# A change to a kernel

A Trainium2 kernel in raw Bass. Each change is traced through the code before it is run; then its result is given, and at the end why.

## The inputs

From the reference program:

~~~python
D_MODEL = 1024
BATCH = 1
SEQ = 256
DEPTH = 1
SSM_EXPAND = 1
D_INNER = SSM_EXPAND * D_MODEL
SSM_HEAD_DIM = 64
SSM_HEADS = D_INNER // SSM_HEAD_DIM
SSM_GROUPS = 4
D_STATE = 128
CONV_K = 4
CONV_DIM = D_INNER + 2 * SSM_GROUPS * D_STATE
SSD_CHUNK = 128
DT_MIN = 1e-3
DT_MAX = 1e-1
NSA_HEAD_DIM = 64
NSA_HEADS = D_MODEL // NSA_HEAD_DIM
NSA_GROUPS = 4
NSA_REP = NSA_HEADS // NSA_GROUPS
NSA_WIDTH = NSA_HEADS * NSA_HEAD_DIM
NSA_KV_WIDTH = NSA_GROUPS * NSA_HEAD_DIM
CMP_BLOCK = 32
CMP_STRIDE = 16
CMP_HIDDEN = 2 * NSA_HEAD_DIM
SEL_BLOCK = 64
SEL_TOPN = 8
WINDOW = 256
Q_BLOCK = 64
N_EXPERTS = 32
TOP_K = 4
D_EXPERT = D_MODEL
SWIGLU_ALPHA = 1.702
SWIGLU_LIMIT = 7.0
NORM_EPS = 1e-5
IN_WIDTHS = (
    D_INNER,
    CONV_DIM,
    SSM_HEADS,
    NSA_WIDTH,
    NSA_KV_WIDTH, NSA_KV_WIDTH,
    NSA_KV_WIDTH, NSA_KV_WIDTH,
    NSA_KV_WIDTH, NSA_KV_WIDTH,
    3 * NSA_HEADS,
    2 * D_MODEL,
)
IN_DIM = int(sum(IN_WIDTHS))
~~~

The reference program's inputs, by name, type and shape:

~~~text
x: float32 [1, 256, 1024]
mix_norm_w: float32 [1, 1024]
w_in: float32 [1, 1024, 7744]
conv_w: float32 [1, 4, 2048]
conv_b: float32 [1, 2048]
dt_bias: float32 [1, 16]
a_log: float32 [1, 16]
d_skip: float32 [1, 16]
ssm_norm_w: float32 [1, 1024]
cmp_pos_k: float32 [1, 32, 64]
cmp_w1_k: float32 [1, 2048, 128]
cmp_w2_k: float32 [1, 128, 64]
cmp_pos_v: float32 [1, 32, 64]
cmp_w1_v: float32 [1, 2048, 128]
cmp_w2_v: float32 [1, 128, 64]
w_branch_ssm: float32 [1, 1024, 1024]
w_branch_nsa: float32 [1, 1024, 1024]
w_out: float32 [1, 1024, 1024]
ffn_norm_w: float32 [1, 1024]
router_w: float32 [1, 1024, 32]
router_b: float32 [1, 32]
w_gate_up: float32 [1, 32, 1024, 2048]
b_gate_up: float32 [1, 32, 2048]
w_down: float32 [1, 32, 1024, 1024]
b_down: float32 [1, 32, 1024]
final_norm_w: float32 [1024]
~~~

## The kernel

This version passes the check below. Parts that the changes do not touch are left out, as marked.

~~~python
from contextlib import ExitStack
import concourse.bass as bass
from concourse import mybir
F32 = mybir.dt.float32
I32 = mybir.dt.int32
U32 = mybir.dt.uint32
F32R = mybir.dt.float32r
ALU = mybir.AluOpType
ACT = mybir.ActivationFunctionType
AX = mybir.AxisListType
P = 128
D = 1024
SEQ = 256
T = SEQ // P
KT = D // P
HEADS = 16
GROUPS = 4
REP = HEADS // GROUPS
DH = 64
CMP_BLOCK, CMP_STRIDE = 32, 16
NCMP = (SEQ - CMP_BLOCK) // CMP_STRIDE + 1
EXPERTS = 32
TOPK = 4
EPS = 1e-5
NEG = -1e30
CAP = 64
RING = 12
UNITS_E = 12
SLOTS = 17
SHARED = 2 * UNITS_E - SLOTS
STREAM = 4
SPLITS = 3
SLOT = 2048
OFF_Z, OFF_XBC, OFF_DT, OFF_Q = 0, 1024, 3072, 3088
OFF_KC, OFF_VC, OFF_KS, OFF_VS, OFF_KW, OFF_VW = 4112, 4368, 4624, 4880, 5136, 5392
OFF_NG, OFF_MG = 5648, 5696
UNITS = ([("xbc", m) for m in range(8)] + [("small", 0), ("kc", 0), ("vc", 0), ("ks", 0), ("kw", 0),
# ... lines 38 to 40 left out
NU = len(UNITS)
SPLIT_UNITS = [u for u, (kind, _) in enumerate(UNITS) if kind not in ("w1k", "w1v")]
POOL_UNITS = [u for n, u in enumerate(SPLIT_UNITS) if UNITS[u][0] in ("mg", "bs")]
# ... lines 44 to 46 left out
    def unit(kind, m=0):
        out.extend([("H", u[(kind, m)]), ("P", u[(kind, m)])])
# ... lines 49 to 121 left out
TOKENS = token_order()
def hybrid_block(nc, x, mix_norm_w, w_in, conv_w, conv_b, dt_bias, a_log, d_skip, ssm_norm_w,
# ... lines 124 to 126 left out
    with ExitStack() as ctx:
        def sb(name, shape, dt=F32):
            return ctx.enter_context(nc.sbuf_tensor(name, shape, dt))
        def sem(name):
            return ctx.enter_context(nc.semaphore(name))
        def part(t, off, *dims):
            n = 1
            for d in dims:
                n *= d
            names = "abcde"[:len(dims)]
            rank = len(t.shape) - 1
            flat = t[:] if rank == 1 else t[:].rearrange(
                "p " + " ".join("wxyz"[:rank]) + " -> p (" + " ".join("wxyz"[:rank]) + ")")
            v = flat[:, off:off + n]
            if len(dims) == 1:
                return v
            return v.rearrange("p (" + " ".join(names) + ") -> p " + " ".join(names),
                               **{c: d for c, d in zip(names[1:], dims[1:])})
        def at_place(name, shape, place, dt=F32R):
            return nc.alloc_sbuf_tensor_at(name, shape, dt, offset=place)
        ring_at = -(-nc.sbuf_base // 32) * 32
        ring = sb("ring", [P, RING, SLOT])
        X = sb("X", [P, T, D])
        ht_at = -(-nc.sbuf_base // 32) * 32
        HT = sb("HT", [P, KT, SEQ])
        XC = sb("XC", [P, 16, SEQ])
        yv_at = -(-nc.sbuf_base // 32) * 32
        YV = sb("YV", [P, 8, SEQ])
        zs_at = -(-nc.sbuf_base // 32) * 32
        ZS = sb("ZS", [P, 8, SEQ])
        XDT = sb("XDT", [P, 3 * D])
        st_at = -(-nc.sbuf_base // 32) * 32
        ST = sb("ST", [P, D])
        E = sb("E", [P, 2, 512])
        GM = sb("GM", [P, 2, P])
        ec_at = -(-nc.sbuf_base // 32) * 32
        EC = sb("EC", [P, 2, 512])
        CTE = sb("CTE", [P, 2, 512])
        QT = sb("QT", [P, 8, SEQ])
        KD = sb("KD", [P, 2, GROUPS, SEQ])
        th_at = -(-nc.sbuf_base // 32) * 32
        TH = sb("TH", [P, 2, 512])
        VT = sb("VT", [P, 2, T, 256])
        PR = sb("PR", [P, P])
        PC = sb("PC", [P, P])
        PH = sb("PH", [P, 96])
        IDN = sb("IDN", [P, P])
        UPP = sb("UPP", [P, P])
        UST = sb("UST", [P, P])
        ONE = sb("ONE", [P, P])
        CM = sb("CM", [P, 256])
        CMC = sb("CMC", [P, T, 16])
        IOI = sb("IOI", [P, P], I32)
        IOT = sb("IOT", [P, P])
        EIO = sb("EIO", [P, EXPERTS])
        TH3 = sb("TH3", [P, 3])
        HM = sb("HM", [P, 8])
        W2K = sb("W2K", [P, 2, DH])
        W2V = sb("W2V", [P, DH])
        DTB = sb("DTB", [P, HEADS])
        ALG = sb("ALG", [P, HEADS])
        DCOL = sb("DCOL", [P, 8])
        RB = sb("RB", [P, EXPERTS])
        SM = sb("SM", [P, T, 64])
        DT = sb("DT", [P, 8, T, HEADS])
        ADT = sb("ADT", [P, T, HEADS])
        CS = sb("CS", [P, T, HEADS])
        DE = sb("DE", [P, HEADS])
        NG = sb("NG", [P, T, 48])
        ss = sb("ss", [P, 8])
        HID = sb("HID", [P, 2, GROUPS, 16])
        BDK = sb("BDK", [P, GROUPS, 2, 16])
        AMX = sb("AMX", [P, 3, 4, 4])
        slot_at = [ring_at + 4 * SLOT * i for i in range(RING)]
        HTL = at_place("HTL", [P, KT, SEQ], slot_at[STREAM])
        OTL = at_place("OTL", [P, KT, SEQ], slot_at[STREAM + 1])
        WH = [at_place(f"WH{i}", [P, SLOT], slot_at[STREAM + 2 + i]) for i in range(SPLITS)]
        WL = [at_place(f"WL{i}", [P, SLOT], slot_at[STREAM + 2 + SPLITS + i]) for i in range(SPLITS)]
        HTH = at_place("HTH", [P, KT, SEQ], ht_at)
        OTH = at_place("OTH", [P, KT, SEQ], zs_at)
        YSH = at_place("YSH", [P, KT, SEQ], ec_at)
        YSL = at_place("YSL", [P, KT, SEQ], yv_at)
        HTHF, HTLF, OTHF, YSHF = [t[:].bitcast(F32) for t in (HTH, HTL, OTH, YSH)]
        WHF = [t[:].bitcast(F32) for t in WH]
# ... lines 211 to 222 left out
        def slot_of(s, j):
            return j if s == 0 or j < SHARED else UNITS_E + j - SHARED
        VBD = part(ST, 0, 2, 8, DH)
        PCS = part(E, 0, T, HEADS, 16)
        PCT = part(E, 512, T, 2, P)
        CSR = part(EC, 512, 512)
        BTK = part(ZS, 0, GROUPS, P)
        HIDT = part(ST, 0, 5, P)
        KCP = EC[:].rearrange("p h (m j) -> p h m j", j=8)
        VCP = CTE[:].rearrange("p h (m j) -> p h m j", j=8)
        CST = part(GM, 0, 6, T, HEADS)
        RW_ = part(GM, 0, KT, EXPERTS)
        HVR = part(CTE, 0, 2, 2, REP, 16)
        KC2 = part(ZS, 0, GROUPS, SEQ)
        VC2 = part(ZS, 1024, GROUPS, SEQ)
        HN = part(ZS, 0, T, D)
        OT = part(ZS, 0, 8, SEQ)
        GA = part(XC, 0, T, 2048)
        SQ = EC
        SP = [part(XDT, 0, 2, 2, 256), part(XDT, 1024, 2, 2, 256), part(TH, 0, 2, 2, 256)]
        PTS = part(XDT, 2048, 2, 512)
        MG = GA[:, :, 0:D]
        H2 = part(XC, 0, T, D)
        H2T = part(XC, 2048, KT, SEQ)
        WFF = part(YV, 0, D)
        WFN = part(YV, 1024, D)
        BGU = part(KD, 0, 2048)
        XTS = part(ZS, 0, KT, 2, CAP)
        SGA = part(ZS, 1024, 512)
        GBU = part(ZS, 1536, 512)
        LBU = part(HT, 0, 512)
        ABU = part(HT, 512, 512)
        ATS = part(HT, 1024, 4, P)
        YSB = part(HT, 1536, 512)
        CTS = part(QT, 0, 2, T, P)
        SPR = part(QT, 512, T, 2, CAP)
        CPR = part(QT, 768, T, 2, P)
        OHE = part(QT, 1280, 2, CAP)
        C2 = part(QT, 1408, 2, T, 2)
        SLT = part(QT, 1424, T, EXPERTS)
        CWP = part(QT, 1488, T, 2, CAP)
        CW = CWP[:, :, 0, 0:EXPERTS]
        MSK = part(QT, 1744, T, EXPERTS)
        MFAR = part(XDT, 768, T, EXPERTS)
        junk = part(XDT, 832, 4)
        LG = part(QT, 1808, T, EXPERTS)
# ... lines 269 to 271 left out
        RT = part(XDT, 512, 16, T, 8)
        SQX = part(XC, 2048, T, D)
        RJ = part(ring, 0, T, D)
        IX8 = sb("IX8", [P, T, 8], U32)
        RCI = sb("RCI", [P, 1], I32)
        psum = ctx.enter_context(nc.psum_tensor("psum", [P, 8, 512], F32))
        ring_full = [sem(f"ring_full{i}") for i in range(STREAM)]
        slot_full = [sem(f"slot_full{i}") for i in range(SLOTS)]
        unit_done = sem("unit_done")
        x_in = [sem(f"x_in{t}") for t in range(T)]
        wl_pool = sem("wl_pool")
        proj_free = [sem(f"proj_free{i}") for i in range(3)]
        (rows_in, small_in, late_in, const_done, dve_own, act_own, pool_own, hn_ready, ht_full,
         ht_act, par_full, par_ready, hv_done, th_ready, th_used, xd_done, dt_e, dt_w, dt_l, adt_ready,
         s1_full, cs_ready, de_ready, xt_full, xdt_ready, bt_ready, xde_ready, a_full, csb_read,
         gm_ready, e_exp, ecs_done, m_done, cte_done, y_full, y_read, st_full, st_ready, csr_full,
         csr_ready, kcp_ready, hid_act, hid_full, hid_t3, hid_th, hid_ready, hvr_ready, k2_full,
         k2_ready, v2_full, v2_ready, gy_ready, sq_ready, gn_full, rb_ready, yn_ready, cs_full, cs_sub,
         cs_exp, cp_ready, cp_full, cp_read, sc_full, nm_ready, ex_done, w_ready, p_ready, pt_full,
         pt_act, pt_dve, pv_full, pv_read, mg_ready, mt_full, mt_ready, x2_ready, ss_ready, sq_root,
         h2_ready, h2t_full, h2t_act, h2t_dve, rt_full, lg_ready, mx_ready, te_ready, msk_ready,
         rk_full, slot_ready, round_ready, cwt_full, final_in, norm_ready, stored, prep_done, xte_full,
         xte_ready, gu_read, ct_full, ct_ready, y_ready, o_full, o_read, g_ready, sig_ready, act_ready,
         at_full, at_ready, zero_ready, cw_ready, gn_read, sq2_ready, bd_in, spr_ready, wh_ready,
         wl_ready, ys_high, ys_ready, ht_low, mt_low, ot_high) = [sem(n) for n in (
            "rows_in small_in late_in const_done dve_own act_own pool_own hn_ready ht_full ht_act "
            "par_full par_ready hv_done th_ready th_used xd_done dt_e dt_w dt_l adt_ready s1_full "
            "cs_ready de_ready xt_full xdt_ready bt_ready xde_ready a_full csb_read gm_ready e_exp "
            "ecs_done m_done cte_done y_full y_read st_full st_ready csr_full csr_ready kcp_ready "
            "hid_act hid_full hid_t3 hid_th hid_ready hvr_ready k2_full k2_ready v2_full v2_ready "
            "gy_ready sq_ready gn_full rb_ready yn_ready cs_full cs_sub cs_exp cp_ready cp_full cp_read "
            "sc_full nm_ready ex_done w_ready p_ready pt_full pt_act pt_dve pv_full pv_read mg_ready "
            "mt_full mt_ready x2_ready ss_ready sq_root h2_ready h2t_full h2t_act h2t_dve rt_full "
            "lg_ready mx_ready te_ready msk_ready rk_full slot_ready round_ready cwt_full final_in "
            "norm_ready stored prep_done xte_full xte_ready gu_read ct_full ct_ready y_ready o_full "
            "o_read g_ready sig_ready act_ready at_full at_ready zero_ready cw_ready gn_read sq2_ready "
            "bd_in spr_ready wh_ready wl_ready ys_high ys_ready ht_low mt_low ot_high").split()]
        loads = {u: 2 if UNITS[u][0] == "small" else 1 for u in range(NU)}
        full_at, slot_total = {}, [0] * STREAM
        for u in range(NU):
            slot_total[u % STREAM] += 16 * loads[u]
            full_at[u] = slot_total[u % STREAM]
        bank_of, freed, uses = {}, {}, [0] * 3
        n = 0
        for u, (kind, _) in enumerate(UNITS):
            if kind in ("w1k", "w1v"):
                continue
            bank_of[u], freed[u] = n % 3, uses[n % 3]
            uses[n % 3] += 1
            n += 1
        def slot_view(u, *dims):
            return part(ring, (u % STREAM) * SLOT, *dims)
        def bank(b, *dims, off=0):
            n = 1
            for d in dims:
                n *= d
            v = psum[:, b, off:off + n]
            if len(dims) == 1:
                return v
            names = "abcde"[:len(dims)]
            return v.rearrange("p (" + " ".join(names) + ") -> p " + " ".join(names),
                               **{c: d for c, d in zip(names[1:], dims[1:])})
        at_unit = {x: n for n, x in enumerate(UNITS)}
        def taken(eng, kind, m=0):
            u = at_unit[(kind, m)]
            eng.wait_ge(proj_free[bank_of[u]], freed[u] + 1)
        def low_ready(eng, i):
            u = SPLIT_UNITS[i]
            done = [w for w in SPLIT_UNITS[:i + 1] if (w in POOL_UNITS) == (u in POOL_UNITS)]
            eng.wait_ge(wl_pool if u in POOL_UNITS else wl_ready, len(done))
        class Own:
            def __init__(self, eng, s):
                self.eng, self.s, self.n = eng, s, 0
            def mark(self, ins):
                self.n += 1
                ins.then_inc(self.s, 1)
            def settle(self):
                self.eng.wait_ge(self.s, self.n)
        EX2 = EXPERTS // 2
        PAIR = 2 * UNITS_E
        def slot_loads(i, s, j):
            return i * 32 + 16 * (s + 1) if j < SHARED else i * 16 + 16
        def rounds(eng):
            eng.wait_ge(round_ready, 1)
            r = eng.value_load(RCI[0:1, 0:1], min_val=1, max_val=4)
            return r
        block = ctx.enter_context(nc.Block())
        @block.sync
        def _(sp):
# ... lines 361 to 363 left out
            def w_cols(w, c0, n):
                return w[0, :, c0:c0 + n].rearrange("(k p) n -> p k n", p=P)
            first = {"z": OFF_Z, "xbc": OFF_XBC, "q": OFF_Q, "kc": OFF_KC, "vc": OFF_VC, "ks": OFF_KS,
                     "vs": OFF_VS, "kw": OFF_KW, "vw": OFF_VW, "mg": OFF_MG}
            for u, (kind, m) in enumerate(UNITS):
                if u == 2:
                    sp.dma_start(DTB[:], dt_bias[0].partition_broadcast(P)).then_inc(small_in, 16)
# ... lines 371 to 389 left out
                elif kind in ("w1k", "w1v"):
                    w1 = cmp_w1_k if kind == "w1k" else cmp_w1_v
                    sp.dma_start(slot_view(u, 16, P), w1[0].rearrange("(k p) n -> p k n", p=P)).then_inc(full, 16)
                else:
                    w = {"bs": w_branch_ssm, "bn": w_branch_nsa, "wo": w_out}.get(kind, w_in)
                    sp.dma_start(slot_view(u, KT, 256), w_cols(w, first.get(kind, 0) + 256 * m, 256)
                                 ).then_inc(full, 16)
            def load(e, s, j):
                dst = places[slot_of(s, j)]
                if j < 8:
                    src = w_gate_up[0, e, P * j:P * j + P, :].rearrange("(k p) n -> p k n", p=P)
                    dst = dst.rearrange("p (k n) -> p k n", k=1)
                else:
                    src = w_down[0, e, 256 * (j - 8):256 * (j - 8) + 256, :].rearrange("(k p) n -> p k n", p=P)
                    dst = dst.rearrange("p (k n) -> p k n", k=2)
                sp.dma_start(dst, src).then_inc(slot_full[slot_of(s, j)], 16)
            for u in range(SLOTS):
                if u < 3:
# ... lines 408 to 431 left out
            for t in range(T):
                sp.wait_ge(norm_ready, t + 1)
                sp.dma_start(out[0, P * t:P * t + P], RJ[:, t]).then_inc(stored, 16)
            sp.wait_ge(stored, 16 * T)
        @block.gpsimd
        def _(pool):
# ... lines 438 to 480 left out
            for kind, k in TOKENS:
                if kind == "W" and k in POOL_UNITS:
                    i = SPLIT_UNITS.index(k)
                    pool.wait_ge(wh_ready, i + 1)
                    g.tensor_tensor(WL[i % SPLITS][:], slot_view(k, SLOT), WHF[i % SPLITS], ALU.subtract
                                    ).then_inc(wl_pool, 1)
# ... lines 487 to 528 left out
            own.settle()
            pool.sem_inc(zero_ready, 1)
        @block.tensor
        def _(pe):
            mm = nc.tensor.matmul
            def tr(o, i):
                return nc.tensor.transpose(o, i, IDN[:, :])
            pe.wait_ge(const_done, 1)
            pe.wait_ge(rows_in, 16 * 6)
            tr(bank(4, P), PR[:]).then_inc(par_full, 1)
            for b in range(4):
                for kk in range(2):
                    for t in range(T):
                        if b == 0 and kk == 0:
                            pe.wait_ge(hn_ready, t + 1)
                        ins = tr(bank(b, 2, T, P)[:, kk, t], HN[:, t, P * (2 * b + kk):P * (2 * b + kk + 1)])
                ins.then_inc(ht_full, 1)
            pe.wait_ge(const_done, 2)
            def half_unit(u, half):
                kind, m = UNITS[u]
                b = bank_of[u]
                if half == 0:
                    if freed[u]:
                        pe.wait_ge(proj_free[b], freed[u])
                    if u == 0:
                        pe.wait_ge(ht_low, 1)
                    if kind == "bs" and m == 0:
                        pe.wait_ge(ys_ready, 1)
                    if kind == "bn" and m == 0:
                        pe.wait_ge(pv_read, 16)
                feature_major = kind in ("xbc", "kc", "vc", "ks", "kw", "q", "z")
                high, low = {"bs": (YSH, YSL), "bn": (OTH, OTL)}.get(kind, (HTH, HTL))
                rows = slice(P * half, P * half + P)
                nco = 64 if kind == "small" else 256
                i = SPLIT_UNITS.index(u)
                wh, wl = part(WH[i % SPLITS], 0, KT, nco), part(WL[i % SPLITS], 0, KT, nco)
                if half == 0:
                    pe.wait_ge(wh_ready, i + 1)
                for n, (w, src) in enumerate(((wh, high), (wh, low), (wl, high))):
                    if n == 2 and half == 0:
                        low_ready(pe, i)
                    for k in range(KT):
                        if half == 0 and n < 2 and k % 2 == 0 and u == 0:
                            pe.wait_ge((ht_act, ht_low)[n], k // 2 + 1)
                        if half == 0 and n < 2 and k % 2 == 0 and u == at_unit[("wo", 0)]:
                            pe.wait_ge((mt_ready, mt_low)[n], k // 2 + 1)
                        if feature_major:
                            ins = mm(bank(b, 2, SEQ)[:, half], w[:, k, rows], src[:, k, :],
                                     start=(n == 0 and k == 0), stop=(n == 2 and k == KT - 1))
                        else:
                            ins = mm(bank(b, 2, nco)[:, half], src[:, k, rows], w[:, k, :],
                                     start=(n == 0 and k == 0), stop=(n == 2 and k == KT - 1))
                if half == 1:
                    ins.then_inc(unit_done, 1)
            for kind, k in TOKENS:
                if kind == "H":
# ... lines 585 to 593 left out
                elif kind == "XT":
                    c, half = k // 2, k % 2
                    if k in (1, 3):
                        pe.wait_ge(xdt_ready, k)
                    if k == 2:
                        pe.wait_ge(bt_ready, 1)
                    for j in range(4):
                        ins = tr(bank(5, 4, P)[:, j], XC[:, 4 * half + j, P * c:P * c + P])
                    ins.then_inc(xt_full, 1)
                elif kind == "BT":
# ... lines 604 to 607 left out
                elif kind == "HID":
                    pe.wait_ge(kcp_ready, 4)
                    for kv in ("w1k", "w1v"):
                        pe.wait_ge(ring_full[at_unit[(kv, 0)] % STREAM], full_at[at_unit[(kv, 0)]])
                    for j in range(16):
                        for kv, src in ((0, KCP), (1, VCP)):
# ... lines 614 to 618 left out
                elif kind == "HT":
                    pe.wait_ge(hid_act, 1)
                    tr(bank(7, P, off=P), HIDT[:, 4]).then_inc(hid_full, 1)
                elif kind == "K2":
                    pe.wait_ge(hid_ready, 1)
# ... lines 624 to 791 left out
            ins.then_inc(rt_full, 1)
            pe.wait_ge(msk_ready, 1)
            mm(bank(3, EXPERTS), UST[:], MSK[:, 0], start=True, stop=True)
            mm(bank(3, EXPERTS, off=32), ONE[:], MSK[:, 0], start=True, stop=False)
            mm(bank(3, EXPERTS, off=32), UST[:], MSK[:, 1], start=False, stop=True)
            mm(bank(3, EXPERTS, off=64), ONE[:], MSK[:, 0], start=True, stop=False)
            mm(bank(3, EXPERTS, off=64), ONE[:], MSK[:, 1], start=False, stop=True).then_inc(rk_full, 1)
            pe.wait_ge(cw_ready, 1)
            for t in range(T):
                ins = tr(bank(4, T, P)[:, t], CWP[:, t].rearrange("p a b -> p (a b)"))
            ins.then_inc(cwt_full, 1)
            def gather():
                for k in range(KT):
                    for t in range(T):
                        ins = mm(bank(5 + k // 4, P, off=P * (k % 4)), H2[:, t, P * k:P * k + P],
                                 SPR[:, t].rearrange("p a b -> p (a b)"), start=(t == 0), stop=(t == T - 1))
                ins.then_inc(xte_full, 1)
            def combine(n, s):
                pe.wait_ge(o_read, n * 2 + 1)
                for t in range(T):
                    for h in range(2):
                        r = slice(64 * h, 64 * h + 64)
                        ins = mm(psum[:, 3 + 2 * t + h, :], CTS[r, 1 - s, t], YSB[r, :], start=True, stop=True)
                    ins.then_inc(o_full, 1)
            r = rounds(pe)
            with pe.Fori(0, r * EX2) as i:
                for s in range(2):
                    n = i * 2 + s
                    if s == 0:
                        pe.wait_ge(spr_ready, i + 1)
                        pe.wait_ge(o_read, n * 2 + 1)
                        gather()
                        pe.wait_ge(prep_done, i + 1)
                    pe.wait_ge(gu_read, n + 1)
                    for c in range(4):
# ... lines 827 to 865 left out
        def _(act):
# ... lines 867 to 874 left out
                at += nrow
            act.wait_ge(x_in[0], 16)
            a(part(YV, 0, D), X[:, 0], ACT.Square, accum_out=ss[:, 0:1]).then_inc(ss_ready, 1)
            act.wait_ge(dve_own, 1)
            a(ss[:, 2:4], ss[:, 0:2], ACT.Sqrt).then_inc(sq_root, 1)
            def split(u):
                i = SPLIT_UNITS.index(u)
                act.wait_ge(ring_full[u % STREAM], full_at[u])
                if i >= SPLITS:
                    act.wait_ge(unit_done, SPLIT_UNITS[i - SPLITS] + 1)
                n = KT * (64 if UNITS[u][0] == "small" else 256)
                a(WH[i % SPLITS][:, 0:n], slot_view(u, n), ACT.Copy).then_inc(wh_ready, 1)
            split(0)
            act.wait_ge(par_ready, 1)
            for b in range(4):
                act.wait_ge(ht_full, b + 1)
                for kk in range(2):
                    ins = a(HTH[:, 2 * b + kk], bank(b, 2, SEQ)[:, kk], ACT.Copy,
                            scale=PC[:, 2 * b + kk:2 * b + kk + 1])
                ins.then_inc(ht_act, 1)
            split(1)
            n_th = 0
            for kind, k in TOKENS:
                if kind == "W":
                    split(k)
                elif kind == "LD":
                    act.wait_ge(pv_read, 16)
                    act.wait_ge(unit_done, at_unit[("bs", 3)] + 1)
                    act.dma_start(RW_, router_w[0].rearrange("(k p) e -> p k e", p=P)).then_inc(late_in, 16)
                    act.dma_start(WFF, ffn_norm_w[0].partition_broadcast(P)).then_inc(late_in, 16)
                    act.dma_start(WFN, final_norm_w.partition_broadcast(P)).then_inc(late_in, 16)
                    act.dma_start(BGU[0:EXPERTS, :], b_gate_up[0]).then_inc(late_in, 16)
                elif kind == "YS":
                    act.wait_ge(yn_ready, 4)
                    a(YSH[:], YV[:], ACT.Copy).then_inc(ys_high, 1)
                elif kind == "P":
                    what, m = UNITS[k]
                    if what == "wo":
                        act.wait_ge(x2_ready, m + 1)
                        for t in range(T):
                            ins = a(SQX[:, t, 256 * m:256 * m + 256], X[:, t, 256 * m:256 * m + 256], ACT.Square,
                                    accum_out=RT[:, 9, t, m:m + 1])
                        ins.then_inc(sq2_ready, 1)
                        if m == 0:
# ... lines 919 to 948 left out
                    elif what == "vw":
                        a(VT[:, 1], pv, ACT.Copy).then_inc(proj_free[b], 1)
                    elif what == "q":
                        a(QT[:, 2 * m:2 * m + 2], pv, ACT.Copy).then_inc(proj_free[b], 1)
                    elif what == "z":
                        if n_th >= 2:
# ... lines 955 to 1009 left out
                elif kind == "CT":
                    act.wait_ge(csr_full, 1)
                    act.wait_ge(cte_done, 4)
                    act.wait_ge(y_full, 8)
                    a(CSR, psum[:, 5], ACT.Copy).then_inc(csr_ready, 1)
                elif kind == "CS":
                    act.wait_ge(cs_sub, 1)
                    a(PCS[:], PCS[:], ACT.Exp).then_inc(cs_exp, 1)
                elif kind == "CP":
                    act.wait_ge(cp_full, 1)
                    a(PCT[:], bank(5, T, 2, P), ACT.Copy).then_inc(cp_read, 1)
                elif kind == "SC":
                    b, nk = k % 3, P * (k // 8 + 1)
# ... lines 1023 to 1029 left out
                elif kind == "PT":
                    n = 2 * P * (k // 8 + 1)
                    act.wait_ge(pt_full, k + 1)
                    if k >= 1:
                        act.wait_ge(pv_full, k)
                    a(PTS[:, 0, 0:n], psum[:, 5, 0:n], ACT.Copy).then_inc(pt_act, 1)
                elif kind == "PV":
                    t, j = k // 8, k % 8
                    act.wait_ge(pv_full, k + 1)
                    a(OTH[:, j, P * t:P * t + P], bank(7, P), ACT.Copy).then_inc(ot_high, 1)
                elif kind == "MT":
                    act.wait_ge(mt_full, k + 1)
# ... lines 1042 to 1044 left out
            for h in range(2):
                act.dma_start(YSB[64 * h:64 * h + EXPERTS], b_down[0][:, 512 * h:512 * h + 512]
                              ).then_inc(bd_in, 16)
            act.wait_ge(lg_ready, 1)
            a(ss[:, 2:4], ss[:, 0:2], ACT.Sqrt).then_inc(sq_root, 1)
            a(junk[:, 0:1], ss[:, 6:7], ACT.Exp)
            for b in (0, 1, 3):
                act.wait_ge(h2t_full, b + 1)
                a(H2T[:, 2 * b:2 * b + 2].rearrange("p a b -> p (a b)"), psum[:, 3 + b], ACT.Copy
                  ).then_inc(h2t_act, 1)
            act.wait_ge(mx_ready, 1)
            for t in range(T):
                ins = a(RT[:, 2, t, 0:TOPK], MX8[:, t, 0:TOPK], ACT.Exp, bias=RT[:, 1, t, 0:1],
                        accum_out=RT[:, 3, t, 0:1])
            ins.then_inc(te_ready, 1)
            def tokens_in():
                for b in range(2):
                    ins = a(XTS[:, 4 * b:4 * b + 4].rearrange("p a b c -> p (a b c)"), psum[:, 5 + b], ACT.Copy)
                ins.then_inc(xte_ready, 1)
            act.wait_ge(cwt_full, 1)
            own.mark(a(CTS[:, 1], bank(4, T, P), ACT.Copy))
            own.settle()
# ... lines 1067 to 1071 left out
            with act.Fori(0, r * EX2) as i:
                for s in range(2):
                    n = i * 2 + s
                    if s == 0:
                        act.wait_ge(xte_full, i + 1)
                        tokens_in()
                    act.wait_ge(ct_full, n + 1)
                    a(CTS[:, s], bank(7, T, P), ACT.Copy).then_inc(ct_ready, 1)
                    act.wait_ge(g_ready, n + 1)
                    a(SGA, GBU, ACT.Sigmoid, scale=1.702).then_inc(sig_ready, 1)
                    act.wait_ge(at_full, n + 1)
                    a(ATS.rearrange("p a b -> p (a b)"), psum[:, 7], ACT.Copy).then_inc(at_ready, 1)
                    act.wait_ge(unit_done, n * UNITS_E + (NU + UNITS_E))
                    a(YSB, psum[:, 2], ACT.Copy).then_inc(y_ready, 1)
            a(junk[:, 0:1], ss[:, 6:7], ACT.Sqrt)
            for t in range(T):
                act.wait_ge(final_in, t + 1)
                a(SQX[:, t], X[:, t], ACT.Square, accum_out=ss[:, t:t + 1]).then_inc(ss_ready, 1)
            act.wait_ge(lg_ready, 3)
            a(ss[:, 2:4], ss[:, 0:2], ACT.Sqrt).then_inc(sq_root, 1)
        @block.vector
        def _(dve):
            own = Own(dve, dve_own)
            v = nc.vector
            def inv_rms(n, done):
                dve.wait_ge(ss_ready, 2 * n)
                done(v.tensor_scalar(ss[:, 0:2], ss[:, 0:2], 1.0 / D, EPS, ALU.mult, ALU.add))
                dve.wait_ge(sq_root, n)
                own.mark(v.reciprocal(ss[:, 4:6], ss[:, 2:4]))
                own.settle()
# ... lines 1102 to 1105 left out
            for t in range(T):
                v.tensor_scalar(HN[:, t], X[:, t], ss[:, 4 + t:5 + t], None, ALU.mult).then_inc(hn_ready, 1)
            own.mark(v.memset(ss[:, 6:7], EPS))
            dve.wait_ge(par_full, 1)
            own.mark(v.tensor_copy(PC[:], bank(4, P)))
            own.settle()
            own.mark(v.tensor_scalar(PH[:, 0:80], PC[:, 16:96], 0.5, None, ALU.mult))
            own.mark(v.tensor_scalar(PH[:, 80:88], PC[:, 8:16], 0.5, None, ALU.mult))
            own.settle()
            dve.sem_inc(par_ready, 1)
            def split(u):
                i = SPLIT_UNITS.index(u)
                dve.wait_ge(wh_ready, i + 1)
                n = KT * (64 if UNITS[u][0] == "small" else 256)
                v.tensor_tensor(WL[i % SPLITS][:, 0:n], slot_view(u, n), WHF[i % SPLITS][:, 0:n], ALU.subtract
                                ).then_inc(wl_ready, 1)
            for b in range(4):
                dve.wait_ge(ht_act, b + 1)
                for kk in range(2):
                    j = 2 * b + kk
                    ins = v.scalar_tensor_tensor(out=HTL[:, j], in0=bank(b, 2, SEQ)[:, kk],
                                                 scalar=PC[:, j:j + 1], in1=HTHF[:, j], op0=ALU.mult,
                                                 op1=ALU.subtract)
                ins.then_inc(ht_low, 1)
            split(0)
            split(1)
            n_th = 0
            for kind, k in TOKENS:
                if kind == "W":
                    if k not in POOL_UNITS:
                        split(k)
                elif kind == "YS":
                    dve.wait_ge(ys_high, 1)
                    v.tensor_tensor(YSL[:], YV[:], YSHF, ALU.subtract).then_inc(ys_ready, 1)
                elif kind == "PV":
                    t, j = k // 8, k % 8
                    dve.wait_ge(ot_high, k + 1)
                    v.tensor_tensor(OTL[:, j, P * t:P * t + P], bank(7, P), OTHF[:, j, P * t:P * t + P],
                                    ALU.subtract).then_inc(pv_read, 1)
                elif kind == "MT":
                    dve.wait_ge(mt_ready, k + 1)
                    v.scalar_tensor_tensor(out=HTL[:, 2 * k:2 * k + 2].rearrange("p a b -> p (a b)"),
                                           in0=psum[:, 3 + k % 2], scalar=0.5,
                                           in1=HTHF[:, 2 * k:2 * k + 2].rearrange("p a b -> p (a b)"),
                                           op0=ALU.mult, op1=ALU.subtract).then_inc(mt_low, 1)
                elif kind == "P":
                    what, m = UNITS[k]
# ... lines 1153 to 1209 left out
                elif kind == "DT":
# ... lines 1211 to 1218 left out
                    dve.wait_ge(dt_w, 1)
                    v.tensor_scalar(DT[:, 3], DT[:, 2], 1.0, None, ALU.add).then_inc(dt_e, 1)
                    dve.wait_ge(dt_e, 2)
                    own.mark(v.scalar_tensor_tensor(out=DT[:, 6], in0=DT[:, 3], scalar=-1.0, in1=DT[:, 2],
# ... lines 1223 to 1344 left out
                elif kind == "CS":
# ... lines 1346 to 1355 left out
                    v.tensor_tensor(PCS[:], PCS[:], CST[:, 0].unsqueeze(3).to_broadcast([P, T, HEADS, 16]),
                                    ALU.subtract).then_inc(cs_sub, 1)
                    dve.wait_ge(cs_exp, 1)
                    own.mark(v.tensor_reduce(CST[:, 1], PCS[:], AX.X, ALU.add))
# ... lines 1360 to 1369 left out
                elif kind == "SC":
# ... lines 1371 to 1385 left out
                    own.settle()
                    v.tensor_scalar(AMX[:, b, 1], AMX[:, b, 0], -1.0, None, ALU.mult).then_inc(nm_ready, 1)
                elif kind == "RW":
                    t, j, b = k // 8, k % 8, k % 3
# ... lines 1390 to 1406 left out
            own.settle()
            v.tensor_scalar(ss[:, 0:2], ss[:, 0:2], 1.0 / D, EPS, ALU.mult, ALU.add).then_inc(lg_ready, 1)
            dve.wait_ge(sq_root, 2)
            own.mark(v.reciprocal(ss[:, 4:6], ss[:, 2:4]))
# ... lines 1411 to 1431 left out
            own.settle()
            v.tensor_copy(RT[:, 0], IX8[:]).then_inc(mx_ready, 1)
            dve.wait_ge(mx_ready, 1)
            for t in range(T):
                own.mark(v.tensor_tensor(OH4[:, t], EIO[:].unsqueeze(1).to_broadcast([P, TOPK, EXPERTS]),
                                         RT[:, 0, t, 0:TOPK].unsqueeze(2).to_broadcast([P, TOPK, EXPERTS]),
                                         ALU.is_equal))
            own.settle()
            for t in range(T):
                own.mark(v.tensor_reduce(MSK[:, t], OH4[:, t].rearrange("p q e -> p e q"), AX.X, ALU.add))
            own.settle()
            dve.sem_inc(msk_ready, 1)
            own.mark(v.tensor_scalar(MFAR, MSK, -1e4, 1e4, ALU.mult, ALU.add))
            dve.wait_ge(te_ready, 1)
            for t in range(T):
                own.mark(v.reciprocal(RT[:, 4, t, 0:1], RT[:, 3, t, 0:1]))
            own.settle()
            for t in range(T):
                own.mark(v.tensor_scalar(RT[:, 5, t, 0:TOPK], RT[:, 2, t, 0:TOPK], RT[:, 4, t, 0:1], None, ALU.mult))
            own.settle()
            for t in range(T):
                own.mark(v.tensor_tensor(OW4[:, t], OH4[:, t], RT[:, 5, t, 0:TOPK].unsqueeze(2)
                                         .to_broadcast([P, TOPK, EXPERTS]), ALU.mult))
            own.settle()
            dve.wait_ge(zero_ready, 1)
            for t in range(T):
                for h in range(2):
                    own.mark(v.tensor_reduce(CWP[:, t, h, 0:EXPERTS], OW4[:, t].rearrange("p q e -> p e q"),
                                             AX.X, ALU.add))
            own.settle()
            dve.sem_inc(cw_ready, 1)
            dve.wait_ge(rk_full, 1)
            own.mark(v.tensor_tensor(SLT, bank(3, T, EXPERTS), MFAR, ALU.add))
            own.mark(v.tensor_reduce(RT[:, 6, 0, 0:1], bank(3, EXPERTS, off=64), AX.X, ALU.max))
            own.settle()
            for t in range(T):
                for s in range(2):
                    own.mark(v.tensor_scalar(SPR[:, t, s], IOT[:, 0:CAP], SLT[:, t, s:s + 1], None, ALU.is_equal))
            own.settle()
            dve.sem_inc(spr_ready, 1)
            dve.sem_inc(o_read, 1)
            own.mark(v.tensor_scalar(RT[:, 7, 0, 0:3], TH3[:], RT[:, 6, 0, 0:1], None, ALU.is_lt))
            own.settle()
            own.mark(v.tensor_reduce(RT[:, 8, 0, 0:1], RT[:, 7, 0, 0:3], AX.X, ALU.add))
            own.settle()
            own.mark(v.tensor_scalar(RCI[:], RT[:, 8, 0, 0:1], 1.0, None, ALU.add))
            own.settle()
            dve.sem_inc(round_ready, 1)
            dve.sem_inc(slot_ready, 1)
            def prepare(e0, base, first=False):
                cols = bass.ds(e0, 2)
                if first:
                    dve.sem_inc(dve_own, 4)
                v.tensor_copy(C2[:, 0], SLT[:, :, cols]).then_inc(dve_own, 1)
                v.tensor_copy(C2[:, 1], CW[:, :, cols]).then_inc(dve_own, 1)
                v.tensor_copy(OHE[0:EXPERTS], IDN[0:EXPERTS, cols].unsqueeze(2)
                              .to_broadcast([EXPERTS, 2, CAP])).then_inc(dve_own, 1)
                dve.wait_ge(dve_own, base + (7 if first else 3))
                if not first:
                    for t in range(T):
                        for s in range(2):
                            v.tensor_scalar(SPR[:, t, s], IOT[:, 0:CAP], C2[:, 0, t, s:s + 1], None,
                                            ALU.is_equal).then_inc(dve_own, 1)
                    dve.wait_ge(dve_own, base + 7)
                    dve.sem_inc(spr_ready, 1)
                v.tensor_scalar(SLT[:, :, cols], SLT[:, :, cols], float(-CAP), None, ALU.add).then_inc(dve_own, 1)
                for t in range(T):
                    for s in range(2):
                        v.tensor_scalar(CPR[:, t, s], IOT[:], C2[:, 0, t, s:s + 1], C2[:, 1, t, s:s + 1],
                                        ALU.is_equal, ALU.mult).then_inc(dve_own, 1)
                dve.wait_ge(dve_own, base + 12)
                dve.sem_inc(prep_done, 1)
            PREP = 12
            prepare(0, own.n, first=True)
            base = own.n + PREP
            per = PREP + 2
            dve.sem_inc(gu_read, 1)
            r = rounds(dve)
            with dve.Fori(0, r * EX2) as i:
# ... lines 1511 to 1532 left out
            for t in range(T):
                dve.wait_ge(o_full, nexp * 2 + (t + 1))
                xo = X[:, t].rearrange("p (a b) -> p a b", a=2)
                v.tensor_tensor(xo, xo, psum[:, 3 + 2 * t:5 + 2 * t, :], ALU.add).then_inc(final_in, 1)
            dve.wait_ge(final_in, T)
            dve.wait_ge(ss_ready, 4)
            v.tensor_scalar(ss[:, 0:2], ss[:, 0:2], 1.0 / D, EPS, ALU.mult, ALU.add).then_inc(lg_ready, 2)
            dve.wait_ge(sq_root, 3)
            v.reciprocal(ss[:, 4:6], ss[:, 2:4]).then_inc(lg_ready, 1)
            dve.wait_ge(lg_ready, 4)
            for t in range(T):
                v.scalar_tensor_tensor(out=RJ[:, t], in0=X[:, t], scalar=ss[:, 4 + t:5 + t], in1=WFN,
                                       op0=ALU.mult, op1=ALU.mult).then_inc(norm_ready, 1)
_INS = ['x', 'mix_norm_w', 'w_in', 'conv_w', 'conv_b', 'dt_bias', 'a_log', 'd_skip', 'ssm_norm_w',
        'cmp_pos_k', 'cmp_w1_k', 'cmp_w2_k', 'cmp_pos_v', 'cmp_w1_v', 'cmp_w2_v', 'w_branch_ssm',
        'w_branch_nsa', 'w_out', 'ffn_norm_w', 'router_w', 'router_b', 'w_gate_up', 'b_gate_up', 'w_down',
        'b_down', 'final_norm_w']
def kernel(**inputs):
# ... lines 1551 to 1556 left out
    for name in _INS:
        a = _np.ascontiguousarray(inputs[name])
        arrays[f"in_{name}_dram"] = a
        args.append(nc.dram_tensor(f"in_{name}_dram", a.shape, _mybir.dt.from_np(a.dtype), kind="ExternalInput").ap())
    args.append(nc.dram_tensor("out_0_dram", (1, 256, 1024), _mybir.dt.float32, kind="ExternalOutput").ap())
# ... lines 1562 to 1565 left out
~~~

## The check

Each version is built for the chip and then run in the instruction-level simulator with its race detector on. The run must end, and the outputs must be finite and agree with the reference within bounds. A version can fail by a data race, a semaphore race, a deadlock, NaN or inf, wrong values, a read of memory that it has not written, or a refusal by the build. The simulator fills memory that was never written with NaN and refuses most reads of bytes that still belong to an earlier tile.

## Change 1, to the kernel above

~~~diff
--- before.py
+++ after.py
@@ -290,7 +290,7 @@
          cs_exp, cp_ready, cp_full, cp_read, sc_full, nm_ready, ex_done, w_ready, p_ready, pt_full,
          pt_act, pt_dve, pv_full, pv_read, mg_ready, mt_full, mt_ready, x2_ready, ss_ready, sq_root,
          h2_ready, h2t_full, h2t_act, h2t_dve, rt_full, lg_ready, mx_ready, te_ready, msk_ready,
-         rk_full, slot_ready, round_ready, cwt_full, final_in, norm_ready, stored, prep_done, xte_full,
+         rk_full, round_ready, cwt_full, final_in, norm_ready, stored, prep_done, xte_full,
          xte_ready, gu_read, ct_full, ct_ready, y_ready, o_full, o_read, g_ready, sig_ready, act_ready,
          at_full, at_ready, zero_ready, cw_ready, gn_read, sq2_ready, bd_in, spr_ready, wh_ready,
          wl_ready, ys_high, ys_ready, ht_low, mt_low, ot_high) = [sem(n) for n in (
@@ -302,7 +302,7 @@
             "gy_ready sq_ready gn_full rb_ready yn_ready cs_full cs_sub cs_exp cp_ready cp_full cp_read "
             "sc_full nm_ready ex_done w_ready p_ready pt_full pt_act pt_dve pv_full pv_read mg_ready "
             "mt_full mt_ready x2_ready ss_ready sq_root h2_ready h2t_full h2t_act h2t_dve rt_full "
-            "lg_ready mx_ready te_ready msk_ready rk_full slot_ready round_ready cwt_full final_in "
+            "lg_ready mx_ready te_ready msk_ready rk_full round_ready cwt_full final_in "
             "norm_ready stored prep_done xte_full xte_ready gu_read ct_full ct_ready y_ready o_full "
             "o_read g_ready sig_ready act_ready at_full at_ready zero_ready cw_ready gn_read sq2_ready "
             "bd_in spr_ready wh_ready wl_ready ys_high ys_ready ht_low mt_low ot_high").split()]
@@ -331,6 +331,7 @@
             names = "abcde"[:len(dims)]
             return v.rearrange("p (" + " ".join(names) + ") -> p " + " ".join(names),
                                **{c: d for c, d in zip(names[1:], dims[1:])})
+        NORM_BANKS = (3, 5, 6, 7)
         at_unit = {x: n for n, x in enumerate(UNITS)}
         def taken(eng, kind, m=0):
             u = at_unit[(kind, m)]
@@ -541,7 +542,7 @@
                     for t in range(T):
                         if b == 0 and kk == 0:
                             pe.wait_ge(hn_ready, t + 1)
-                        ins = tr(bank(b, 2, T, P)[:, kk, t], HN[:, t, P * (2 * b + kk):P * (2 * b + kk + 1)])
+                        ins = tr(bank(NORM_BANKS[b], 2, T, P)[:, kk, t], HN[:, t, P * (2 * b + kk):P * (2 * b + kk + 1)])
                 ins.then_inc(ht_full, 1)
             pe.wait_ge(const_done, 2)
             def half_unit(u, half):
@@ -550,8 +551,6 @@
                 if half == 0:
                     if freed[u]:
                         pe.wait_ge(proj_free[b], freed[u])
-                    if u == 0:
-                        pe.wait_ge(ht_low, 1)
                     if kind == "bs" and m == 0:
                         pe.wait_ge(ys_ready, 1)
                     if kind == "bn" and m == 0:
@@ -564,12 +563,15 @@
                 wh, wl = part(WH[i % SPLITS], 0, KT, nco), part(WL[i % SPLITS], 0, KT, nco)
                 if half == 0:
                     pe.wait_ge(wh_ready, i + 1)
-                for n, (w, src) in enumerate(((wh, high), (wh, low), (wl, high))):
-                    if n == 2 and half == 0:
+                passes = [(wh, high), (wh, low), (wl, high)]
+                if u == 0:
+                    passes = [(wh, high), (wl, high), (wh, low)]
+                for n, (w, src) in enumerate(passes):
+                    if w is wl and half == 0:
                         low_ready(pe, i)
                     for k in range(KT):
-                        if half == 0 and n < 2 and k % 2 == 0 and u == 0:
-                            pe.wait_ge((ht_act, ht_low)[n], k // 2 + 1)
+                        if half == 0 and u == 0 and k % 2 == 0 and n != 1:
+                            pe.wait_ge(ht_act if n == 0 else ht_low, k // 2 + 1)
                         if half == 0 and n < 2 and k % 2 == 0 and u == at_unit[("wo", 0)]:
                             pe.wait_ge((mt_ready, mt_low)[n], k // 2 + 1)
                         if feature_major:
@@ -884,12 +886,11 @@
                     act.wait_ge(unit_done, SPLIT_UNITS[i - SPLITS] + 1)
                 n = KT * (64 if UNITS[u][0] == "small" else 256)
                 a(WH[i % SPLITS][:, 0:n], slot_view(u, n), ACT.Copy).then_inc(wh_ready, 1)
-            split(0)
             act.wait_ge(par_ready, 1)
             for b in range(4):
                 act.wait_ge(ht_full, b + 1)
                 for kk in range(2):
-                    ins = a(HTH[:, 2 * b + kk], bank(b, 2, SEQ)[:, kk], ACT.Copy,
+                    ins = a(HTH[:, 2 * b + kk], bank(NORM_BANKS[b], 2, SEQ)[:, kk], ACT.Copy,
                             scale=PC[:, 2 * b + kk:2 * b + kk + 1])
                 ins.then_inc(ht_act, 1)
             split(1)
@@ -1119,15 +1120,17 @@
                 n = KT * (64 if UNITS[u][0] == "small" else 256)
                 v.tensor_tensor(WL[i % SPLITS][:, 0:n], slot_view(u, n), WHF[i % SPLITS][:, 0:n], ALU.subtract
                                 ).then_inc(wl_ready, 1)
+            dve.wait_ge(ring_full[0], full_at[0])
+            v.tensor_copy(WH[0][:], slot_view(0, SLOT)).then_inc(wh_ready, 1)
+            split(0)
             for b in range(4):
                 dve.wait_ge(ht_act, b + 1)
                 for kk in range(2):
                     j = 2 * b + kk
-                    ins = v.scalar_tensor_tensor(out=HTL[:, j], in0=bank(b, 2, SEQ)[:, kk],
+                    ins = v.scalar_tensor_tensor(out=HTL[:, j], in0=bank(NORM_BANKS[b], 2, SEQ)[:, kk],
                                                  scalar=PC[:, j:j + 1], in1=HTHF[:, j], op0=ALU.mult,
                                                  op1=ALU.subtract)
                 ins.then_inc(ht_low, 1)
-            split(0)
             split(1)
             n_th = 0
             for kind, k in TOKENS:
@@ -1464,20 +1467,20 @@
             own.mark(v.tensor_tensor(SLT, bank(3, T, EXPERTS), MFAR, ALU.add))
             own.mark(v.tensor_reduce(RT[:, 6, 0, 0:1], bank(3, EXPERTS, off=64), AX.X, ALU.max))
             own.settle()
-            for t in range(T):
-                for s in range(2):
+            def gathers(*pairs):
+                for t, s in pairs:
                     own.mark(v.tensor_scalar(SPR[:, t, s], IOT[:, 0:CAP], SLT[:, t, s:s + 1], None, ALU.is_equal))
+            own.mark(v.tensor_scalar(RT[:, 7, 0, 0:3], TH3[:], RT[:, 6, 0, 0:1], None, ALU.is_lt))
+            gathers((0, 0), (0, 1))
+            own.settle()
+            own.mark(v.tensor_reduce(RT[:, 8, 0, 0:1], RT[:, 7, 0, 0:3], AX.X, ALU.add))
+            gathers((1, 0))
+            own.settle()
+            v.tensor_scalar(RCI[:], RT[:, 8, 0, 0:1], 1.0, None, ALU.add).then_inc(round_ready, 1)
+            gathers((1, 1))
             own.settle()
             dve.sem_inc(spr_ready, 1)
             dve.sem_inc(o_read, 1)
-            own.mark(v.tensor_scalar(RT[:, 7, 0, 0:3], TH3[:], RT[:, 6, 0, 0:1], None, ALU.is_lt))
-            own.settle()
-            own.mark(v.tensor_reduce(RT[:, 8, 0, 0:1], RT[:, 7, 0, 0:3], AX.X, ALU.add))
-            own.settle()
-            own.mark(v.tensor_scalar(RCI[:], RT[:, 8, 0, 0:1], 1.0, None, ALU.add))
-            own.settle()
-            dve.sem_inc(round_ready, 1)
-            dve.sem_inc(slot_ready, 1)
             def prepare(e0, base, first=False):
                 cols = bass.ds(e0, 2)
                 if first:
~~~

### Trace

1. The diff, hunk by hunk.
- Both semaphore lists lose `slot_ready`; the DVE increment of it goes too.
- `NORM_BANKS = (3, 5, 6, 7)`: the startup transposes of `HN`, the ACT reads into `HTH` and the DVE reads into `HTL` move from banks 0..3.
- `half_unit`: the early `ht_low >= 1` wait goes. Unit 0 runs its passes as (wh,high), (wl,high), (wh,low), with `low_ready` tied to `w is wl` and the `ht_act`/`ht_low` waits on passes 0 and 2.
- ACT loses `split(0)`. DVE gains a wait on `ring_full[0]`, `v.tensor_copy(WH[0][:], slot_view(0, SLOT)).then_inc(wh_ready, 1)`, and an earlier `split(0)`.
- Router tail: `RT[:, 7]`, `RT[:, 8]`, `RCI` and the four `SPR` tiles are interleaved; `RCI` now signals `round_ready` directly.

2. `slot_ready`. The name leaves the tuple and the string together, so the unpacking stays balanced. No printed line waits on it; an unseen wait cannot be checked. Closed on the printed lines.

3. Banks. Could a transpose to bank 3, 5, 6 or 7 meet another user? The parameter transpose uses bank 4, and units 0, 1, 2 take banks 0, 1, 2 by `bank_of[u] = n % 3`. For b=1 the transposes go to bank 5, `ht_full` reaches 2, ACT reads bank 5, increments `ht_act`, then DVE waits `ht_act >= 2` and reads. Reads of one bank by ACT and DVE are therefore ordered. The next PE user of bank 5 is a later token such as `XT`. PE has by then passed unit 0's last pass, whose k=6 wait is `ht_low >= 4`. Tensor matmuls start and complete in program order, and that wait covers all four DVE readers. Closed.

4. Unit 0's accumulation. `start=(n == 0 and k == 0)` still marks the first matmul of each half and `stop` the last. Halves run one after the other on bank 0. Does the dropped early `ht_low` wait matter? It guarded bank 0 while that bank held transposes; now it does not. Pass 0 waits `ht_act` 1..4 at k=0,2,4,6; pass 1 reads `high`, already complete; pass 2 waits `ht_low` 1..4. For other units the order is unchanged and `w is wl` selects n==2, the same place as before. `part` builds each view once per call, so the identity test holds. Closed.

5. Deadlock at startup? DVE waits `ring_full[0] >= full_at[0]` = 16, a DMA with no printed dependence on DVE. It then copies, splits, and waits `ht_act`, which ACT supplies after `par_ready` (already sent by DVE) and `ht_full`. PE's `hn_ready` and `par_full` precede this. No cycle.

6. Operand legality. `WH[0]` is F32R in SBUF, the source is F32 in SBUF, 2048 elements each; unit 0 is `("xbc", 0)`, with n = 8*256 = 2048. DVE already writes F32R tiles such as `HTL`. `split(0)` subtracts the copied value, so the high/low pair stays consistent.

7. `wh_ready` increments. Before, every one came from ACT, in one FIFO order: units 0, 1, 2, so `wh_ready >= i + 1` named exactly unit i. Now the first comes from the DVE copy and the second from ACT's `split(1)`:
 `a(WH[i % SPLITS][:, 0:n], slot_view(u, n), ACT.Copy).then_inc(wh_ready, 1)`.
 Is ACT's increment ordered after DVE's? ACT's path to `split(1)` waits `par_ready >= 1`, `ht_full` 1..4, and `ring_full[1] >= full_at[1]`. DVE raises `par_ready` before its wait on `ring_full[0]` and its copy. `ht_full` comes from PE, which depends on `hn_ready` and on the parameter transpose, both upstream of the copy. `split(1)` has i = 1 < SPLITS, so there is no `unit_done` wait. Nothing in that chain depends on the copy.

8. Consequence of step 7. PE unit 0 waits `wh_ready >= 1` and then reads `WH[0]`. Either increment can satisfy that value. Let the DVE copy run late: ACT finishes the four `HTH` groups and `split(1)`, `wh_ready` is 1, PE has `ht_act` 4, and the matmul reads `WH[0]` while DVE has not written it. DVE's own `split(0)` wait, `dve.wait_ge(wh_ready, 1)`, has the same ambiguity: ACT's increment can release it while the DVE copy is in flight. The Trainium skill's VectorE page says consecutive DVE operations without a semaphore do not make a read-after-write safe, so program order alone does not rescue that read.

9. Could a later wait re-establish the order for PE? `low_ready(pe, 0)` waits `wl_ready >= 1`, but it comes after pass 0 has read `WH[0]`. `ht_low` waits are in pass 2. DVE's `split(1)` waits `wh_ready >= 2`, which needs both increments and is sound. For i >= 3 ACT waits `unit_done`, so later counts are ordered. Only the value 1 is ambiguous, for PE and for DVE. By estimated timing the DVE copy probably finishes before ACT's eight scaled copies and its 2048-wide copy, so the values may well come out right in one run; the ordering defect remains.

10. `wl_ready`. DVE alone increments it, unit 0 then unit 1, before any token work. `WL[0]` is written once `split(0)` runs, and PE waits 1 before pass 1. Fine apart from step 8.

11. Router tail. `RT[:, 7]` reads `RT[:, 6]` after a `settle`; the first two `SPR` tiles follow `SLT`'s settle. A second `settle` covers `RT[:, 7]` before the reduce, and a third covers `RT[:, 8]` before `RCI`. `round_ready` is attached to the `RCI` instruction, so `value_load` after `round_ready >= 1` sees the completed write. The fourth `SPR` tile settles before `spr_ready`. `own.n` drops by one because `RCI` is no longer marked, but `prepare(0, own.n, first=True)` and `base = own.n + PREP` are relative. Closed.

12. Weighing. The router tail, banks and pass order hold. The one fault is `wh_ready`: increments from DVE and ACT with no order between them, and two waits for 1 that either may meet. The detector should meet it at the startup waits, as a semaphore race; the accompanying unordered access to `WH[0]` could be named a data race instead. A pass would need the detector to judge only the order that occurred. The forecast is a failure by semaphore race.

Verdict before the run: it fails with a semaphore race (chance of passing: 10 in 100).

### Result

The version failed with a semaphore race.

~~~text
SemaphoreRace: Activation (I-3817) increments semaphore 241:wh_ready from 1 to 2 and is not ordered after DVE (I-4415)'s wait for it >= 1, which can be met by DVE (I-4413) (incremented it to 1) and also by this update: on hardware the wait may pass after either.
~~~

## Trying a fix

Steps 7 and 8 found it. Activation I-3817 is ACT's `split(1)` raising semaphore 241, `wh_ready`, from 1 to 2; DVE I-4413 is the new copy, and I-4415 the wait in `split(0)`. ACT's increment must follow I-4413; one ACT wait also serves PE's wait for 1.

~~~diff
--- before.py
+++ after.py
@@ -894,4 +894,5 @@
                             scale=PC[:, 2 * b + kk:2 * b + kk + 1])
                 ins.then_inc(ht_act, 1)
+            act.wait_ge(wh_ready, 1)
             split(1)
             n_th = 0
~~~

ACT now raises `wh_ready` to 2 only after the DVE copy's increment, so waits for 1 in DVE and PE can be met by that copy alone. Every count stays. The copy needs nothing that ACT does later, so no cycle arises. A second fault could still sit in left-out ring reloads or the moved banks, but the printed order supports both; a pass is likely. Chance of passing: 88 in 100.

The patched version passed the check.

The run confirms that the one ACT wait removes the reported race and that the startup ends; the patched version was not run on a chip. The patch cures the fault: the semaphore's first increment is now the DVE copy's. It gives up an overlap: ACT's `split(1)` can no longer run before or during that copy. The moved banks, the pass order and the router tail passed with it, none tested alone. The try said that the printed order supports the ring reloads too; the waits before those reloads are in left-out lines, so for them only the pass speaks.

## Why change 1 failed

The deciding rule is the one the message applies: an increment that a `>=` wait did not count, but that could help meet it in place of one it counted, must be ordered after that wait, or after the increments that the wait did count. ACT's satisfied neither; the patched line supplies the second. Before the change, each `wh_ready` increment came from ACT's own queue in unit order, which protected both waits.

A chip could be harmed: if the DVE copy runs late, PE could read `WH[0]` unwritten.

The trace in hindsight. Step 7 decided it, by asking whether ACT's increment is ordered after DVE's; step 8 named the very DVE wait the message reports, and PE's wait besides. Step 9 overstates with "which needs both increments" and "Only the value 1 is ambiguous". ACT's `split(2)` has i = 2 < 3, so it too lacks a `unit_done` wait; units 1 and 2 from ACT alone make 2 on the printed lines, unless a left-out token waits first. `WH[1]` would still be written by then, since ACT is FIFO. The patched version closes this too, because its wait stands before both of ACT's increments. Step 3's "The next PE user of bank 5 is a later token" rests on left-out lines. The pass agrees with the closures of banks, pass order and router tail, in the simulator only.

To carry over. When one producer of a counting semaphore moves to another engine, check for every wait whether the other engine's increment can arrive first, and whether anything orders it after that wait or after the increments that the wait is meant to count.
